# A change to a kernel

A Trainium2 kernel in raw Bass. Each change is traced through the code before it is run; then its result is given, and at the end why.

## The inputs

From the reference program:

~~~python
D_MODEL = 1024
BATCH = 1
SEQ = 256
DEPTH = 1
DEC_BATCH = 8
DEC_SEQ = 1
PAST_LEN = 1024
PAGE_SIZE = 128
ATT_HEADS = 8
ATT_HD = D_MODEL // ATT_HEADS
ATT_W = ATT_HEADS * ATT_HD
ROT_DIM = ATT_HD // 4
ROPE_THETA = 500000.0
MOBA_BLOCK = 256
MOBA_TOPK = 3
Q_BLOCK = 64
ML_HEADS = 4
ML_HD = D_MODEL // ML_HEADS
ML_W = ML_HEADS * ML_HD
ML_CHUNK = 64
EPS = 1e-6
SPLIT_SIZES = (ATT_W, ATT_W, ATT_W, ATT_W, ML_W, ML_W, ML_W, ML_W, ML_W, D_MODEL, D_MODEL, ML_HEADS, ML_HEADS)
PROJ_W = 4 * ATT_W + 5 * ML_W + 2 * D_MODEL + 2 * ML_HEADS
kernel_name = 'moba_mlstm_parallel_hybrid_step'
_drawn_inputs = setup_inputs
def setup_inputs(seed: int = 0) -> dict:
    key = jax.random.key(seed)
    ks = jax.random.split(key, 20)
    n_pages = PAST_LEN // PAGE_SIZE
    n_used = DEC_BATCH * n_pages
    n_pool = (n_used * 5) // 4
    nrm = jax.random.normal
    page_table = jax.random.permutation(ks[0], n_pool)[:n_used].reshape(DEC_BATCH, n_pages).astype(jnp.int32)
    b_gates = jnp.concatenate([0.1 * nrm(ks[1], (DEPTH, ML_HEADS)), 3.0 + 0.5 * nrm(ks[2], (DEPTH, ML_HEADS))], axis=-1)
    return {
        'x_prompt': nrm(ks[3], (BATCH, SEQ, D_MODEL), jnp.float32),
        'x_sample': nrm(ks[4], (DEC_BATCH, DEC_SEQ, D_MODEL), jnp.float32),
        'cache_k': nrm(ks[5], (DEPTH, n_pool, PAGE_SIZE, ATT_HEADS, ATT_HD), jnp.float32),
        'cache_v': nrm(ks[6], (DEPTH, n_pool, PAGE_SIZE, ATT_HEADS, ATT_HD), jnp.float32),
        'page_table': page_table,
        'state_mlstm_C': 0.05 * nrm(ks[7], (DEPTH, DEC_BATCH, ML_HEADS, ML_HD, ML_HD), jnp.float32),
        'state_mlstm_n': 0.1 * nrm(ks[8], (DEPTH, DEC_BATCH, ML_HEADS, ML_HD), jnp.float32),
        'state_mlstm_m': 0.5 * nrm(ks[9], (DEPTH, DEC_BATCH, ML_HEADS), jnp.float32),
        'norm_w': 1.0 + 0.02 * nrm(ks[10], (DEPTH, D_MODEL), jnp.float32),
        'w_in': nrm(ks[11], (DEPTH, D_MODEL, PROJ_W), jnp.float32) * D_MODEL ** -0.5,
        'b_gates': b_gates,
        'q_norm_w': 1.0 + 0.02 * nrm(ks[12], (DEPTH, ATT_HD), jnp.float32),
        'k_norm_w': 1.0 + 0.02 * nrm(ks[13], (DEPTH, ATT_HD), jnp.float32),
        'mh_norm_w': 1.0 + 0.02 * nrm(ks[14], (DEPTH, ML_HD), jnp.float32),
        'w_proj_attn': nrm(ks[15], (DEPTH, ATT_W, D_MODEL), jnp.float32) * ATT_W ** -0.5,
        'w_proj_mlstm': nrm(ks[16], (DEPTH, ML_W, D_MODEL), jnp.float32) * ML_W ** -0.5,
        'w_out': nrm(ks[17], (DEPTH, D_MODEL, D_MODEL), jnp.float32) * D_MODEL ** -0.5,
    }
def setup_inputs(seed=0):
    import zlib
    import numpy as np
    out = dict(_drawn_inputs(seed))
    spreads = {}
    factors = {'cache_k': 3.907,
     'cache_v': 3.163,
     'q_norm_w': 8.0,
     'k_norm_w': 7.568,
     'mh_norm_w': 23.896}
    for name, (base, spread) in spreads.items():
        noise = np.random.default_rng([zlib.crc32(name.encode()), seed]).standard_normal(out[name].shape)
        drawn = base * np.exp(spread * noise) if base else spread * noise
        out[name] = __import__('jax').numpy.asarray(drawn.astype(out[name].dtype))
    for name, factor in factors.items():
        out[name] = (out[name] * factor).astype(out[name].dtype)
    return out
~~~

## The kernel

This version passes the check below. Parts that the changes do not touch are left out, as marked.

~~~python
from contextlib import ExitStack
import numpy as np
import concourse.bass as bass
from concourse import mybir
F32 = mybir.dt.float32
F32R = mybir.dt.float32r
I32 = mybir.dt.int32
ALU = mybir.AluOpType
ACT = mybir.ActivationFunctionType
AX = mybir.AxisListType
ds = bass.ds
P = 128
D = 1024
SEQ = 256
NB = 8
T = SEQ + NB
KC = D // P
HEADS = 8
HD = 128
MH = 4
MHD = 256
EC = MHD // P
PAST = 1024
PAGE = 128
PAGES = PAST // PAGE
BLOCK = 256
PPB = BLOCK // PAGE
NBLK = PAST // BLOCK
TOPK = 3
ROT = HD // 4
THETA = 500000.0
EPS = 1e-6
SCALE = HD ** -0.5
BIG = 1e30
AQ, AK, AV, AZ, MQ, MK, MV, MO, MZ, GA, GM, GATES = (D * i for i in range(12))
GROUPS = [AK, MQ, MK, MV, AV, AZ, MO, MZ]
CHUNKS = 2 * len(GROUPS)
WRAW = 2
WSPLIT = 4
AHEAD = 3
LO = 32
KSLOTS = 4
VSLOTS = 4
CSLOTS = NB
OUTER = 3
JOBS = 4
C_ID, C_ONE, C_ROT, C_MASK, C_TRIT, C_COS, C_SIN, C_DEL, C_RANK, C_EPS, C_PICK, C_PICKB, C_END = (
    0, 128, 256, 384, 768, 896, 896 + T, 896 + 2 * T, 896 + 2 * T + 64, 896 + 2 * T + 96, 896 + 2 * T + 97, 896 + 2 * T + 113, 896 + 2 * T + 121)
VG = 4
VW = D // VG
VC = 32
BODY = JOBS * CHUNKS
LAST = BODY + 5 * KC
START, PERIOD = 1, 9
SUMS, SELECT, SHIFT, VALUES, TOTAL, GATHER, COLUMNS, OUT = 8, 9, 10, 11, 13, 18, 19, 20
def due(g, lag):
    b, left = divmod(g - START - lag, PERIOD)
    return b if left == 0 and 0 <= b < NB else None
def key_page(g):
    b, pg = divmod(g - START, PERIOD)
    return b * PAGES + pg if 0 <= b < NB and pg < PAGES else None
def value_pair(g):
    for p in range(PAGES // 2):
        b = due(g, VALUES + 2 * p)
        if b is not None:
            return b, p
    return None
class Chain:
    def __init__(self, eng, sem):
        self.eng, self.sem, self.n = eng, sem, 0
    def link(self, ins):
        self.n += 1
        ins.then_inc(self.sem, 1)
        self.eng.wait_ge(self.sem, self.n)
    def step(self, ins):
        self.n += 1
        ins.then_inc(self.sem, 1)
    def join(self):
        self.eng.wait_ge(self.sem, self.n)
def build(nc, a, o):
    ctx = ExitStack()
    with ctx:
        def sb(name, shape, dt=F32):
            return ctx.enter_context(nc.sbuf_tensor(name, shape, dt))
        def sem(name):
            return ctx.enter_context(nc.semaphore(name))
# ... lines 87 to 90 left out
        w2 = sb("w2", [P, WSPLIT, 2, KC, P], F32R)
        xn2 = sb("xn2", [P, 2, KC, T], F32R)
        kpages = sb("kpages", [P, KSLOTS, D])
        vpages = sb("vpages", [P, VSLOTS, D])
        qT = sb("qT", [P, HEADS, T])
        mlg = sb("mlg", [P, KC, T])
        rowbc = sb("rowbc", [P, 2 * SEQ])
        mvs2 = sb("mvs2", [LO + NB, MHD], F32R)
        eye2 = sb("eye2", [LO + NB, NB], F32R)
        nnat = sb("nnat", [NB, D])
        ptab = sb("ptab", [1, NB * PAGES], I32)
        qbc = sb("qbc", [P, 2, D])
        ctmp_at = nc.sbuf_base
# ... lines 104 to 116 left out
        sgm = nc.alloc_sbuf_tensor_at("sgm", [P, KC, T], F32, offset=sgm_at)
        zraw = sb("zraw", [P, 3, 2, T])
        k_nat = sb("k_nat", [P, 2, 256])
        v_nat = sb("v_nat", [P, 2, 256])
        mk_nat = sb("mk_nat", [P, 2, 256])
        mv_nat = sb("mv_nat", [P, 2, 256])
        mks = sb("mks", [NB, MHD])
        mvs = sb("mvs", [NB, MHD])
        att = sb("att", [P, 2, 384])
        pT = sb("pT", [P, 2, 384])
        decay = sb("decay", [P, 2, 384])
        floor = sb("floor", [P, 2, SEQ])
        hT = sb("hT", [P, 2, T])
        va = sb("va", [P, 2, 256])
        nnew = sb("nnew", [1, MHD])
        sco = sb("sco", [P, 2, PAGES, HEADS])
        prob = sb("prob", [P, 2, PAGES * HEADS + VC])
        mlg2_at = nc.sbuf_base
        mlg2 = sb("mlg2", [P, 2, KC, T], F32R)
        cslot = nc.alloc_sbuf_tensor_at("cslot", [P, CSLOTS, EC, MHD], F32, offset=mlg2_at)
        gsm = sb("gsm", [P, 2, 4, 32])
        mx = sb("mx", [P, 2, HEADS])
        gm = sb("gm", [P, 2, HEADS])
        gmax = sb("gmax", [P, NB, HEADS])
        lsum = sb("lsum", [P, NB, HEADS])
        accS = sb("accS", [P, NB, HEADS])
        accr = sb("accr", [P, VW])
# ... lines 144 to 148 left out
        wN = sb("wN", [NB, 3, MH])
# ... lines 150 to 163 left out
        pj = [ctx.enter_context(nc.psum_tensor(f"pj{i}", [P, 512], F32)) for i in range(2)]
        wk = [ctx.enter_context(nc.psum_tensor(f"wk{i}", [P, 512], F32)) for i in range(4)]
        pa = [ctx.enter_context(nc.psum_tensor(f"pa{i}", [P, 512], F32)) for i in range(2)]
# ... lines 167 to 174 left out
        triT = cst[:, C_TRIT:C_TRIT + P]
# ... lines 176 to 183 left out
        ones_w = ones
        rawT = sq
        wt, sw = decay[:, 0, :], decay[:, 1, :]
        emt, dn = floor[:, 0, :], floor[:, 1, :]
        cnew = va
        nso = vT[0:NB, 0, 0:MHD]
        probs = prob[:, :, 0:PAGES * HEADS].rearrange("p o (a h) -> p o a h", a=PAGES)
        gr = zraw[0:MH].rearrange("p a c t -> p (a c) t")
        epi = zraw[:, 0, :, :].rearrange("p c t -> p (c t)")[:, 0:512].rearrange("p (i n) -> p i n", i=8)
        xin = vpages[:, 0:3, :]
        wg = kpages[:, 3, 0:64].rearrange("p (k g) -> p k g", k=KC)
        xnT = mlg
        att2, mrg2 = xn2, mlg2
# ... lines 197 to 200 left out
        n_ps, n_ready = sem("n_ps"), sem("n_ready")
        row_put, row_load, q_put = sem("row_put"), sem("row_load"), sem("q_put")
# ... lines 203 to 210 left out
        dve_step, act_step = sem("dve_step"), sem("act_step")
# ... lines 212 to 215 left out
        x_scaled, xss, nt_ps, qs_ps, q_ready, qs_ready, boot_done = (
            sem("x_scaled"), sem("xss"), sem("nt_ps"), sem("qs_ps"), sem("q_ready"), sem("qs_ready"), sem("boot_done"))
        xhi_ready, xlo_ready = sem("xhi_ready"), sem("xlo_ready")
        proj, norm_ps, ktr_ps, mktr_ps, st_ps, mvtr_ps, g_ps, avtr_ps, den_ps, num_ps = (
            sem(n) for n in "proj norm_ps ktr_ps mktr_ps st_ps mvtr_ps g_ps avtr_ps den_ps num_ps".split())
        qc_ps, vbc_ps, cn_ps, l_ps, pv_ps, sc_ps, acct_ps, ptr_ps, pvh_ps, hst_ps, mln_ps = (
            sem(n) for n in "qc_ps vbc_ps cn_ps l_ps pv_ps sc_ps acct_ps ptr_ps pvh_ps hst_ps mln_ps".split())
        evac, rs_ready, w_ready, ctmp_ready, prob_ready, cn_ready, att_exp, sig_ready, pT_ready, sqh_ready, mrs_ready = (
            sem(n) for n in "evac rs_ready w_ready ctmp_ready prob_ready cn_ready att_exp sig_ready pT_ready sqh_ready mrs_ready".split())
        kT_ready, knat_ready, mk_ready, wl_ready, mv_ready, qm_ready, sw_ready, vnat_ready, g_read, mx_ready = (
            sem(n) for n in "kT_ready knat_ready mk_ready wl_ready mv_ready qm_ready sw_ready vnat_ready g_read mx_ready".split())
        va_ready, h_ready, pm_ready, c_ready, l_read, accr_ready, smax_ready, acc_ready, p_ready, qc_read, hs_ready, attg_ready, hst_read, hmo_ready, mlg_ready, nso_ready, silu_ready = (
            sem(n) for n in "va_ready h_ready pm_ready c_ready l_read accr_ready smax_ready acc_ready p_ready qc_read hs_ready attg_ready hst_read hmo_ready mlg_ready nso_ready silu_ready".split())
        mvlo_ready = sem("mvlo_ready")
        table_load, gmax_ready = sem("table_load"), sem("gmax_ready")
        st_k, st_v, st_c, st_n, st_ns, st_misc, st_y = (sem(n) for n in "st_k st_v st_c st_n st_ns st_misc st_y".split())
# ... lines 232 to 235 left out
        q_dram = nc.dram_tensor("q_dram", (NB, D), F32, kind="Internal").ap()
        rows_dram = nc.dram_tensor("rows_dram", (MH, 2 * SEQ), F32, kind="Internal").ap()
        w_in = a["w_in"][0].rearrange("(k p) n -> p k n", p=P)
        block = ctx.enter_context(nc.Block())
        BOOT_LOADS = 13
        @block.sync
        def _(sp):
            for t in range(2):
                sp.dma_start(xin[:, t, :], a["x_prompt"][0, t * P:(t + 1) * P, :]).then_inc(boot_x, 16)
            sp.dma_start(xin[0:NB, 2, :], a["x_sample"][:, 0, :]).then_inc(boot_x, 16)
            sp.dma_start(cst[:, :], a["consts"]).then_inc(boot, 16)
            sp.dma_start(cols[:, :], a["columns"]).then_inc(boot, 16)
            sp.dma_start(bg[:, :], a["gate_bias"]).then_inc(boot, 16)
            sp.dma_start(kpages[:, 3, 0:64], a["gate_weights"]).then_inc(boot, 16)
            sp.dma_start(nnat[:, :], a["state_mlstm_n"][0].rearrange("b h d -> b (h d)")).then_inc(boot, 16)
            sp.dma_start(mstate[:, :], a["state_mlstm_m"][0]).then_inc(boot, 16)
            def load_w(n, src):
                if n >= WRAW:
                    sp.wait_ge(wlo_ready, 2 * (n - WRAW + 1))
                sp.dma_start(wraw[:, n % WRAW], src).then_inc(wload[n % WRAW], 16)
            def load_states(j, bs):
                for b in bs:
                    if j:
                        sp.wait_ge(cstore[b], 16 * j)
                    sp.dma_start(cslot[:, b], a["state_mlstm_C"][0, b, j:j + 1, :, :].rearrange(
                        "o (c p) e -> p (o c) e", p=P)).then_inc(cload[b], 16)
            for n in range(4):
                load_w(n, w_in[:, :, AQ + 256 * n:AQ + 256 * (n + 1)])
            for j in range(JOBS):
                for k, g in enumerate(GROUPS):
                    load_w(4 + 8 * j + k, w_in[:, :, j * 256 + g:j * 256 + g + 256])
                    if k == 2:
                        load_states(j, (0, 1))
                    if k == 3:
                        load_states(j, (2, 3))
                    if k == 4:
                        load_states(j, (4, 5, 6, 7))
            late = [w_in[:, :, GA:GA + D], w_in[:, :, GM:GM + D]]
            late += [a[name][0].rearrange("(k p) n -> p k n", p=P) for name in ("w_proj_mlstm", "w_proj_attn", "w_out")]
            for m, view in enumerate(late):
                for q in range(4):
                    load_w(36 + 4 * m + q, view[:, :, q * 256:(q + 1) * 256])
                if m == 3:
                    sp.wait_ge(k_used, KSLOTS + NB * PAGES)
                    sp.wait_ge(nso_ready, JOBS)
                    for t in range(2):
                        sp.dma_start(xres[t], a["x_prompt"][0, t * P:(t + 1) * P, :]).then_inc(xres_load, 16)
                    sp.dma_start(xres[2], a["x_sample"][:, 0, :]).then_inc(xres_load, 16)
            for half in range(2):
                sp.wait_ge(ep_y, 4 * (half + 1))
                cut = slice(half * 512, (half + 1) * 512)
                for t in range(2):
                    sp.dma_start(o["y_p"][0, t * P:(t + 1) * P, cut], yout[:, t, cut]).then_inc(st_y, 16)
                sp.dma_start(o["y_s"][:, 0, cut], yout[0:NB, 2, cut]).then_inc(st_y, 16)
            sp.wait_ge(st_y, 96)
            sp.wait_ge(st_k, 16 * JOBS)
            sp.wait_ge(st_v, 16 * JOBS)
            sp.wait_ge(st_c, 16 * JOBS)
            sp.wait_ge(st_n, 16 * JOBS)
            sp.wait_ge(st_ns, 16 * JOBS)
            sp.wait_ge(st_misc, 16 * 4)
            for s in cstore:
                sp.wait_ge(s, 16 * JOBS)
        @block.gpsimd
        def _(pool):
            pool.dma_start(ptab[:, :], a["page_table"].rearrange("(o b) n -> o (b n)", o=1)).then_inc(table_load, 16)
            pool.wait_ge(table_load, 16)
            def page(cache, tile, s, used):
                phys = pool.value_load(ptab[0:1, ds(s, 1)], min_val=0, max_val=cache.shape[1] - 1)
                pool.wait_ge(used, s + 1)
                src = cache[0, ds(phys, 1)].rearrange("o t h d -> t (o h d)")
                return pool.dma_start(tile, src)
            def keys(s):
                page(a["cache_k"], kpages[:, s % KSLOTS, :], s, k_used).then_inc(kload[s % KSLOTS], 16)
            def values(s):
                page(a["cache_v"], vpages[:, s % VSLOTS, :], s, v_used).then_inc(vload[s % VSLOTS], 16)
            def queries(b):
                if b >= 2:
                    pool.wait_ge(k_used, KSLOTS + PAGES * (b - 1))
                pool.dma_start(qbc[:, b % 2, :], q_dram[b:b + 1, :].broadcast_to([P, D])).then_inc(qload[b % 2], 16)
            def decay_rows(j):
                if j:
                    pool.wait_ge(w_ready, j)
                pool.dma_start(rowbc[:, :], rows_dram[j:j + 1, :].broadcast_to([P, 2 * SEQ])).then_inc(row_load, 16)
            for s in range(KSLOTS):
                keys(s)
            for s in range(VSLOTS):
                values(s)
            pool.wait_ge(rows_ready, 1)
            pool.dma_start(rows_dram, rows[:, :, :].rearrange("p a t -> p (a t)")).then_inc(row_put, 16)
            pool.wait_ge(row_put, 16)
            decay_rows(0)
            pool.wait_ge(qs_ready, 2)
            pool.dma_start(q_dram, qs[:, :]).then_inc(q_put, 16)
            pool.wait_ge(q_put, 16)
            queries(0)
            queries(1)
            for g in range(LAST):
                s = key_page(g)
                if s is not None:
                    if s + KSLOTS < NB * PAGES:
                        keys(s + KSLOTS)
                    if s % PAGES == 0 and 2 <= s // PAGES + 1 < NB:
                        queries(s // PAGES + 1)
                b = due(g, SELECT)
                if b is not None:
                    pool.wait_ge(mx_ready, b + 1)
                    nc.gpsimd.partition_all_reduce(gm[:, b % 2, :], mx[:, b % 2, :], P, bass.bass_isa.ReduceOp.max).then_inc(gmax_ready, 1)
                pair = value_pair(g)
                if pair is not None:
                    for s in range(pair[0] * PAGES + 2 * pair[1] + VSLOTS, pair[0] * PAGES + 2 * pair[1] + VSLOTS + 2):
                        if s < NB * PAGES:
                            values(s)
                if g % CHUNKS == 4 and g // CHUNKS + 1 < JOBS:
                    decay_rows(g // CHUNKS + 1)
        @block.tensor
        def _(pe):
            mm = nc.tensor.matmul
            def tr(out, in_, rows_):
                return nc.tensor.transpose(out, in_, ident[0:rows_, 0:rows_])
# ... lines 356 to 373 left out
            def project(bank, n, src, parts=None):
                pe.wait_ge(whi_ready, n + 1)
                q = n % WSPLIT
                for k in range(KC):
                    if parts:
                        pe.wait_ge(parts, k + 1)
                    for g in range(2):
                        mm(bank[:, 0:T], w2[:, q, 0, k, :], src[:, g, k, :], start=(k == 0 and g == 0), stop=False)
                pe.wait_ge(wlo_ready, n + 1)
                for k in range(KC):
                    last = mm(bank[:, 0:T], w2[:, q, 1, k, :], src[:, 0, k, :], start=False, stop=(k == KC - 1))
                last.then_inc(proj, 1)
            def norm_sums(ss, ro, i, src):
                mm(ss[:, 0:T], ones, sq[:, i, :], start=True, stop=True)
                mm(ro[:, 0:T], rot, src, start=True, stop=True).then_inc(norm_ps, 1)
# ... lines 389 to 413 left out
            def query_rows(bank, first):
                for h in range(first, first + 4):
                    last = tr(bank[0:NB, (h - first) * P:(h - first + 1) * P], qT[:, h, SEQ:T], P)
                last.then_inc(qs_ps, 1)
# ... lines 418 to 596 left out
            def sample_tokens():
                pe.wait_ge(ep_dve, 1)
                pe.wait_ge(mrs_ready, JOBS + 1)
                mm(wk[0][:, 0:64], ones, epi[:, 0, :], start=True, stop=True)
                tr(wk[3][0:64, 0:P], kTs[:, :, :].rearrange("p h b -> p (h b)"), P)
                tr(wk[3][0:64, P:2 * P], vTs[:, :, :].rearrange("p h b -> p (h b)"), P).then_inc(ep_ps, 1)
            def y_rows(c):
                pe.wait_ge(yT_ready, c + 1)
                if c >= 4:
                    pe.wait_ge(ep_y, c - 3)
                for t in range(2):
                    tr(ybanks[c % 4][:, t * P:(t + 1) * P], yT[:, c % 2, t * P:(t + 1) * P], P)
                tr(ybanks[c % 4][0:NB, 2 * P:3 * P], yT[:, c % 2, SEQ:T], P).then_inc(y_ps, 1)
# ... lines 610 to 634 left out
        def _(act):
            A = nc.scalar.activation
# ... lines 637 to 641 left out
            for t in range(3):
                R = P if t < 2 else NB
# ... lines 644 to 646 left out
            def split_hi(n):
                pair = n // 2
                act.wait_ge(wload[pair % WRAW], 16 * (pair // WRAW + 1))
                if n >= WSPLIT:
                    act.wait_ge(proj, n + 1 - WSPLIT)
                A(w2[:, n % WSPLIT, 0], wraw[:, pair % WRAW, :, (n % 2) * P:(n % 2 + 1) * P], ACT.Copy).then_inc(whi_ready, 1)
# ... lines 653 to 667 left out
            def head_copy(n, dst, w, i):
                act.wait_ge(proj, n + 1)
                A(dst, pj[n % 2][:, 0:T], ACT.Copy, scale=w)
                A(sq[:, i, :], pj[n % 2][:, 0:T], ACT.Square).then_inc(evac, 1)
            def inv_rms(ss, dst, width):
                ch.link(A(dst, ss, ACT.Ln, scale=1.0 / width, bias=epsc))
                return A(dst, dst, ACT.Exp, scale=-0.5)
            for h in range(HEADS + 1):
# ... lines 676 to 684 left out
                if h == 6:
                    act.wait_ge(wN_in, 1)
                    A(wN[:, :, :], gN[:, 3:6, :], ACT.Exp).then_inc(wN_ready, 1)
                if h >= 1:
                    g = h - 1
# ... lines 690 to 692 left out
                    inv_rms(wk[2 * (g % 2)][:, 0:T], rs[:, g % 2, :], HD).then_inc(rs_ready, 1)
            act.dma_start(o["m_p"], gr[:, 4, SEQ - 1:SEQ]).then_inc(st_misc, 16)
            act.dma_start(o["m_s"][0], msnew[:, :]).then_inc(st_misc, 16)
            def outer_rows(j, pair):
                act.wait_ge(vbc_ps, 4 * j + pair + 1)
                for n in range(2):
                    b = 2 * pair + n
                    if NB * j + b >= OUTER:
                        act.wait_ge(c_ready, NB * j + b - OUTER + 1)
                    for d in range(EC):
                        last = A(ctmp[:, (NB * j + b) % OUTER, d, :], (wk[0], wk[3], wk[0], wk[2])[pair][:, n * MHD:(n + 1) * MHD], ACT.Copy,
                                 scale=kc[:, d, b:b + 1])
                    last.then_inc(ctmp_ready, 1)
            def store_states(j, bs):
                for b in bs:
                    act.wait_ge(c_ready, NB * j + b + 1)
                    act.dma_start(o["C_s"][0, b, j:j + 1, :, :].rearrange("o (c p) e -> p (o c) e", p=P), cslot[:, b]).then_inc(cstore[b], 16)
            def cache_probs(b):
                act.wait_ge(pm_ready, b + 1)
                A(probs[:, b % 2], probs[:, b % 2], ACT.Exp, scale=SCALE).then_inc(prob_ready, 1)
            def output_gate(j):
                act.wait_ge(evac, HEADS + (j + 1) * CHUNKS)
                A(zsig[:, 1], zraw[:, 1], ACT.Sigmoid).then_inc(sig_ready, 1)
                act.wait_ge(mln_ps, j + 1)
                act.wait_ge(kT_ready, 2 * j + 2)
                inv_rms(wk[3][:, 0:T], rs[:, 0, :], MHD).then_inc(mrs_ready, 1)
            for g in range(BODY):
                j, i = g // CHUNKS, g % CHUNKS
                n = HEADS + g
                split_hi(n + AHEAD)
                if i == 0 and j:
                    output_gate(j - 1)
                if i == 1:
                    act.wait_ge(wl_ready, j + 1)
                    act.wait_ge(h_ready, j)
                    u = [uT[:, t, j:j + 1] for t in range(2)]
                    A(wt[:, P:SEQ], rowbc[:, P:SEQ], ACT.Exp, bias=u[0])
                    A(emt, rowbc[:, SEQ:2 * SEQ], ACT.Exp)
                    A(wt[:, 0:P], wt[:, 0:P], ACT.Exp, bias=u[0])
                    A(wt[:, SEQ:384], wt[:, SEQ:384], ACT.Exp, bias=u[1]).then_inc(w_ready, 1)
                if i in (2, 4):
                    n2 = i // 2 - 1
                    act.wait_ge(mlg_ready, j)
                    act.wait_ge(norm_ps, HEADS + 2 * j + n2 + 1)
                    inv_rms(wk[2 * n2][:, 0:T], rs[:, n2, :], HD).then_inc(rs_ready, 1)
                if i in (6, 8):
                    n2 = i // 2 - 3
                    act.wait_ge(smax_ready, 2 * j + n2 + 1)
                    A(att[:, n2, 0:P], att[:, n2, 0:P], ACT.Exp, scale=SCALE, bias=nm[:, n2, 0:1], accum_out=rsum[:, n2, 0:1])
                    A(att[:, n2, P:384], att[:, n2, P:384], ACT.Exp, scale=SCALE, bias=nm[:, n2, 1:2],
                      accum_out=rsum[:, n2, 1:2]).then_inc(att_exp, 1)
                if i == 7:
                    act.wait_ge(mktr_ps, 2 * j + 1)
                    A(mk_nat[:, :, :].rearrange("p t c -> p (t c)"), wk[2][:, :], ACT.Copy).then_inc(mk_ready, 1)
                    act.wait_ge(mktr_ps, 2 * j + 2)
                    act.wait_ge(nso_ready, j)
                    A(mks[:, :], wk[3][0:NB, 0:MHD], ACT.Copy).then_inc(mk_ready, 1)
                if i == 8:
                    act.wait_ge(ktr_ps, j + 1)
                    act.wait_ge(st_k, 16 * j)
                    A(k_nat[:, :, :].rearrange("p t c -> p (t c)"), wk[0][:, :], ACT.Copy).then_inc(knat_ready, 1)
                if i == 9:
                    act.wait_ge(mvtr_ps, 2 * j + 1)
                    A(mv_nat[:, :, :].rearrange("p t c -> p (t c)"), wk[2][:, :], ACT.Copy).then_inc(mv_ready, 1)
                if i == 10:
                    act.wait_ge(mvtr_ps, 2 * j + 2)
                    act.wait_ge(n_ps, j + 1)
                    A(mvs[:, :], wk[3][0:NB, 0:MHD], ACT.Copy)
                    A(mvs2[0:NB, :], wk[3][0:NB, 0:MHD], ACT.Copy).then_inc(mv_ready, 1)
                    act.wait_ge(st_n, 16 * j)
                    A(nnew[:, :], wk[3][0:1, MHD:2 * MHD], ACT.Copy).then_inc(n_ready, 1)
                if i in (9, 11):
                    n2 = (i - 9) // 2
                    act.wait_ge(ptr_ps, 2 * j + n2 + 1)
                    A(pT[:, n2, :], wk[0][:, 0:384], ACT.Copy).then_inc(pT_ready, 1)
                if i == 11:
                    act.wait_ge(avtr_ps, j + 1)
                    act.wait_ge(st_v, 16 * j)
                    A(v_nat[:, :, :].rearrange("p t c -> p (t c)"), wk[2][:, :], ACT.Copy).then_inc(vnat_ready, 1)
                if i == 12:
                    outer_rows(j, 0)
                    act.wait_ge(cn_ps, j + 1)
                    A(cnew[:, :, :].rearrange("p c e -> p (c e)"), wk[2][:, :], ACT.Copy).then_inc(cn_ready, 1)
                if i in (13, 15):
                    outer_rows(j, i // 2 - 5 if i == 13 else 3)
                if i == 14:
                    act.wait_ge(evac, n)
                    A(zraw[:, 2], zraw[:, 2], ACT.Sigmoid).then_inc(sig_ready, 1)
                    A(zsig[:, 0], zraw[:, 0], ACT.Sigmoid).then_inc(sig_ready, 1)
                    outer_rows(j, 2)
                if i == 15:
# ... lines 784 to 787 left out
                    cache_probs(b)
                if i < 2:
                    head_copy(n, kT[:, i, :], qkw[:, 1:2], i)
                else:
                    if i == 8:
                        act.wait_ge(st_ns, 16 * j)
                    if g == 10:
                        act.wait_ge(st_misc, 32)
                        act.wait_ge(boot_done, 1)
                    dst = (mqT, mkT, rawT, vT)[i // 2 - 1][:, i % 2, :] if i < 10 else zraw[:, (0, 2, 1)[i // 2 - 5], i % 2, :]
                    act.wait_ge(proj, n + 1)
                    A(dst, pj[n % 2][:, 0:T], ACT.Copy, scale=MHD ** -0.5 if i // 2 == 2 else 1.0).then_inc(evac, 1)
                if i == 9:
                    act.wait_ge(knat_ready, j + 1)
                    act.dma_start(o["k_p"][:, j * 256:(j + 1) * 256].rearrange("(t p) c -> p t c", p=P), k_nat[:, :, :]).then_inc(st_k, 16)
                if i == 12:
                    act.wait_ge(vnat_ready, j + 1)
                    act.dma_start(o["v_p"][:, j * 256:(j + 1) * 256].rearrange("(t p) c -> p t c", p=P), v_nat[:, :, :]).then_inc(st_v, 16)
                if i == 13:
# ... lines 807 to 812 left out
                if i == 15:
                    store_states(j, (2, 3))
                    act.wait_ge(nso_ready, j + 1)
                    act.dma_start(o["n_s"][0, :, j:j + 1, :].rearrange("b o d -> b (o d)"), nso).then_inc(st_ns, 16)
                if i == 0 and j:
                    store_states(j - 1, (4, 5))
# ... lines 819 to 821 left out
            for i in range(5 * KC):
# ... lines 823 to 834 left out
                if i in (3, 5):
                    for s in cstore:
                        act.wait_ge(s, 16 * JOBS)
                    act.wait_ge(mlg_ready, JOBS)
                    part = slice(0, 4) if i == 3 else slice(4, 8)
# ... lines 840 to 868 left out
        def _(dve):
            V = nc.vector
            ch = Chain(dve, dve_step)
            dve.wait_ge(boot_x, 48)
            for t in range(3):
                R = P if t < 2 else NB
                dve.wait_ge(xss, t + 1)
                V.tensor_scalar(xin[0:R, t, :], xin[0:R, t, :], ssx[0:R, t, 2:3], None, ALU.mult).then_inc(x_scaled, 1)
            def split_lo(n):
                dve.wait_ge(whi_ready, n + 1)
                q, slot, half = n % WSPLIT, (n // 2) % WRAW, n % 2
                V.tensor_tensor(w2[:, q, 1], wraw[:, slot, :, half * P:(half + 1) * P], w2[:, q, 0], ALU.subtract).then_inc(wlo_ready, 1)
# ... lines 881 to 906 left out
            def rope_norm(x, r, ro, done):
                ch.step(V.tensor_tensor(hT[:, 0, :], ro[:, 0:T], sin, ALU.mult))
                ch.link(V.tensor_tensor(x, x, cos, ALU.mult))
                ch.link(V.tensor_tensor(x, x, hT[:, 0, :], ALU.add))
                V.tensor_tensor(x, x, r, ALU.mult).then_inc(done, 1)
            for h in range(HEADS):
# ... lines 913 to 937 left out
                if h == 6:
                    dve.wait_ge(wN_ready, 1)
                    V.tensor_tensor(gexp[:, :, :], wN[:, :, :].rearrange("p g h -> p (g h)").unsqueeze(2).broadcast_to([NB, 12, NB]),
                                    ident[0:NB, 0:NB].unsqueeze(1).broadcast_to([NB, 12, NB]), ALU.mult).then_inc(gexp_ready, 1)
            ch.step(V.tensor_copy(qTs[:, :, :], qT[:, :, SEQ:T]))
            dve.wait_ge(bcg_ps, 2)
# ... lines 944 to 949 left out
            def score_page(s):
                b, pg = s // PAGES, s % PAGES
                if pg == 0:
                    dve.wait_ge(qload[b % 2], 16 * (b // 2 + 1))
                dve.wait_ge(kload[s % KSLOTS], 16 * (s // KSLOTS + 1))
                for h in range(HEADS):
                    k = kpages[:, s % KSLOTS, h * HD:(h + 1) * HD]
                    last = V.tensor_tensor_reduce(k, k, qbc[:, b % 2, h * HD:(h + 1) * HD], 1.0, 0.0, ALU.mult, ALU.add,
                                                  sco[:, b % 2, pg, h:h + 1])
                last.then_inc(k_used, 1)
            def select(b):
                odd = b % 2
                g4, rk, cmp, cap = (gsm[:, odd, i, :].rearrange("p (n h) -> p n h", n=NBLK) for i in range(4))
                dve.wait_ge(g_ps, b + 1)
                V.tensor_reduce(g4, page_sums[odd].rearrange("p (n q h) -> p n h q", n=NBLK, q=PPB), AX.X, ALU.add).then_inc(g_read, 1)
                dve.wait_ge(g_read, b + 1)
                prev = rank0
                for k in range(1, NBLK):
                    n = NBLK - k
                    ch.link(V.tensor_tensor(cmp[:, 0:n], g4[:, 0:n], g4[:, k:NBLK], ALU.is_ge))
                    if k == 1:
                        ch.step(V.tensor_copy(rk[:, 0:1], prev[:, 0:1]))
                        ch.link(V.tensor_tensor(rk[:, k:NBLK], prev[:, k:NBLK], cmp[:, 0:n], ALU.add))
                    else:
                        ch.link(V.tensor_tensor(rk[:, k:NBLK], rk[:, k:NBLK], cmp[:, 0:n], ALU.add))
                    ch.link(V.tensor_tensor(rk[:, 0:n], rk[:, 0:n], cmp[:, 0:n], ALU.subtract))
                ch.link(V.tensor_scalar(cmp, rk, float(TOPK), 2 * BIG, ALU.is_lt, ALU.mult))
                ch.link(V.tensor_scalar(cap, cmp, -BIG, None, ALU.add))
                s4 = sco[:, odd].rearrange("p (n q) h -> p n q h", q=PPB)
                ch.link(V.tensor_tensor(s4, s4, cap.unsqueeze(2).broadcast_to([P, NBLK, PPB, HEADS]), ALU.min))
                V.tensor_reduce(mx[:, odd, :], sco[:, odd].rearrange("p a h -> p h a"), AX.X, ALU.max).then_inc(mx_ready, 1)
            def cache_side(g):
                s = key_page(g)
# ... lines 983 to 988 left out
                if b is not None:
# ... lines 990 to 994 left out
                    V.tensor_tensor(probs[:, b % 2], sco[:, b % 2],
                                    gm[:, b % 2, :].unsqueeze(1).broadcast_to([P, PAGES, HEADS]), ALU.subtract).then_inc(pm_ready, 1)
                b = due(g, TOTAL + 1)
                if b is not None:
# ... lines 999 to 1010 left out
            def keys_side(j, i):
# ... lines 1012 to 1033 left out
                if i == 10:
                    dve.wait_ge(evac, HEADS + j * CHUNKS + 10)
                    ch.step(V.tensor_copy(vTs[:, 2 * j:2 * j + 2, :], vT[:, :, SEQ:T]))
                if i == 14:
                    dve.wait_ge(sig_ready, 3 * j + 2)
                    V.tensor_tensor(zraw[:, 0], zraw[:, 0], zsig[:, 0], ALU.mult).then_inc(silu_ready, 1)
                    dve.wait_ge(silu_ready, j + 1)
                    ch.step(V.tensor_copy(qT[:, 2 * j:2 * j + 2, SEQ:T], zraw[:, 0, :, SEQ:T]))
                    for n in range(2):
                        dve.wait_ge(pvh_ps, j + 1)
                        V.tensor_tensor(qT[:, 2 * j + n, 0:SEQ], wk[1][:, n * SEQ:(n + 1) * SEQ],
                                        zraw[:, 0, n, 0:SEQ], ALU.mult).then_inc(attg_ready, 1)
            def new_states(j, bs):
                for b in bs:
                    dve.wait_ge(ctmp_ready, NB * j + b + 1)
                    V.scalar_tensor_tensor(out=cslot[:, b], in0=cslot[:, b], scalar=bcg[:, 0, j, b:b + 1],
                                           in1=ctmp[:, (NB * j + b) % OUTER], op0=ALU.mult, op1=ALU.add).then_inc(c_ready, 1)
            def states_side(j, i):
                if i == 0:
                    dve.wait_ge(row_load, 16 * (j + 1))
                    dve.wait_ge(n_ps, j)
                    ch.step(V.tensor_tensor(wt[:, 0:P], rowbc[:, 0:P], triT, ALU.add))
                    V.tensor_tensor(wt[:, SEQ:384], rowbc[:, P:SEQ], triT, ALU.add).then_inc(wl_ready, 1)
                if i == 6:
                    dve.wait_ge(evac, HEADS + j * CHUNKS + 6)
                    for half in range(NB // VG):
                        ch.step(V.tensor_copy(qmask[:, :, ds(half * (VG * VC + 1), VG, step=VC)], mqT[:, :, SEQ + half * VG:SEQ + (half + 1) * VG]))
                    ch.step(V.tensor_tensor(qprod[:, 0], nT[:, j, :, :], mqT[:, :, SEQ:T], ALU.mult))
                    ch.step(V.tensor_tensor(kc[:, :, :], mkT[:, :, SEQ:T], bcg[:, 1, j, :].unsqueeze(1).broadcast_to([P, EC, NB]), ALU.mult))
                    V.tensor_tensor(qprod[:, 1], mkT[:, :, SEQ:T], mqT[:, :, SEQ:T], ALU.mult).then_inc(qm_ready, 1)
                if i == 8:
                    dve.wait_ge(st_ps, j + 1)
                    dve.wait_ge(w_ready, j + 1)
                    V.tensor_tensor(sw, wk[3][:, 0:384], wt, ALU.mult).then_inc(sw_ready, 1)
                if i == 9:
                    dve.wait_ge(qc_ps, j + 1)
# ... lines 1070 to 1081 left out
                    ch.step(V.scalar_tensor_tensor(out=sst[:, 2], in0=sst[:, 1], scalar=-1.0, in1=sst[:, 2], op0=ALU.mult, op1=ALU.max))
                    V.tensor_scalar(va[:, 1, :], mv_nat[:, 1, :], wt[:, 383:384], None, ALU.mult).then_inc(va_ready, 1)
                    ch.join()
                    ch.link(V.reciprocal(sst[:, 2], sst[:, 2]))
                    ch.step(V.tensor_tensor(sst[:, 3], w_old, sst[:, 2], ALU.mult))
                    ch.step(V.tensor_tensor(sst[:, 4], sst[:, 0], sst[:, 2], ALU.mult))
                if i == 10:
                    dve.wait_ge(mv_ready, 2 * j + 2)
                    V.tensor_tensor(mvs2[LO:LO + NB, :], mvs[:, :], mvs2[0:NB, :], ALU.subtract).then_inc(mvlo_ready, 1)
                if i == 11:
                    dve.wait_ge(den_ps, j + 1)
                    ch.link(V.tensor_tensor(dn, wk[3][:, 0:SEQ], emt, ALU.max))
                    ch.link(V.scalar_tensor_tensor(out=dn, in0=wk[3][:, 0:SEQ], scalar=-1.0, in1=dn, op0=ALU.mult, op1=ALU.max))
                    ch.link(V.reciprocal(dn, dn))
                    dve.wait_ge(num_ps, j + 1)
                    V.tensor_tensor(hT[:, :, 0:SEQ], wk[1][:, :].rearrange("p (e t) -> p e t", e=EC),
                                    dn.unsqueeze(1).broadcast_to([P, EC, SEQ]), ALU.mult).then_inc(h_ready, 1)
                    by_sample = [sst[:, x].unsqueeze(1).broadcast_to([P, EC, NB]) for x in (3, 4)]
                    dve.wait_ge(hst_ps, j + 1)
                    V.tensor_tensor(hT[:, :, SEQ:T], state_out.rearrange("p (e b) -> p e b", e=EC), by_sample[0],
                                    ALU.mult).then_inc(hst_read, 1)
                    ch.link(V.tensor_tensor(svt[:, :, :], rawT[:, :, SEQ:T], by_sample[1], ALU.mult))
                    dve.wait_ge(hst_read, j + 1)
                    ch.step(V.tensor_tensor(hT[:, :, SEQ:T], hT[:, :, SEQ:T], svt[:, :, :], ALU.add))
                if i == 12:
                    new_states(j, (0, 1))
                if i == 13:
                    new_states(j, (2, 3))
                    dve.wait_ge(avtr_ps, j + 1)
                    ch.link(V.tensor_scalar(nso, mks[:, :], wN[:, 1, j:j + 1], None, ALU.mult))
                    V.scalar_tensor_tensor(out=nso, in0=nnat[:, j * MHD:(j + 1) * MHD], scalar=wN[:, 0, j:j + 1], in1=nso,
                                           op0=ALU.mult, op1=ALU.add).then_inc(nso_ready, 1)
                if i == 14:
                    dve.wait_ge(sig_ready, 3 * j + 1)
                    ch.join()
                    V.tensor_tensor(hT[:, :, :], hT[:, :, :], zraw[:, 2], ALU.mult).then_inc(hmo_ready, 1)
                if i == 15:
                    new_states(j, (4, 5))
            def round_end(j):
                new_states(j, (6, 7))
                dve.wait_ge(sig_ready, 3 * j + 3)
                ch.step(V.tensor_tensor(zraw[:, 1], zraw[:, 1], zsig[:, 1], ALU.mult))
                dve.wait_ge(mrs_ready, j + 2)
                dve.wait_ge(hmo_ready, j + 1)
                for e in range(EC):
                    ch.step(V.scalar_tensor_tensor(out=hT[:, e, :], in0=hT[:, e, :], scalar=mhw[:, e:e + 1], in1=rs[:, 0, :],
                                                   op0=ALU.mult, op1=ALU.mult))
                ch.join()
                V.tensor_tensor(mlg[:, 2 * j:2 * j + 2, :], hT[:, :, :], zraw[:, 1], ALU.mult).then_inc(mlg_ready, 1)
            for g in range(BODY):
                j, i = g // CHUNKS, g % CHUNKS
# ... lines 1133 to 1138 left out
            E = [epi[:, i, :].rearrange("p (h b) -> p h b", h=HEADS) for i in range(8)]
            hb = "p b h -> p h b"
            def token_scores():
                dve.wait_ge(ep_ps, 1)
                ch.link(V.tensor_copy(E[1], wk[0][:, 0:64].rearrange("p (h b) -> p h b", h=HEADS)))
                ch.link(V.tensor_tensor(E[2], E[1], gmax[:, :, :].rearrange(hb), ALU.max))
                ch.step(V.tensor_tensor(E[4], gmax[:, :, :].rearrange(hb), E[2], ALU.subtract))
                ch.link(V.tensor_tensor(E[5], E[1], E[2], ALU.subtract))
                dve.sem_inc(ep_dve, 2)
            def merged_samples():
                dve.wait_ge(ep_act, 1)
                ch.link(V.tensor_tensor(E[6], lsum[:, :, :].rearrange(hb), E[4], ALU.mult))
                ch.link(V.tensor_tensor(E[6], E[6], E[5], ALU.add))
                ch.link(V.reciprocal(E[6], E[6]))
                ch.step(V.tensor_tensor(E[7], accS[:, :, :].rearrange(hb), E[4], ALU.mult))
                ch.link(V.tensor_tensor(E[3], vTs[:, :, :], E[5], ALU.mult))
                ch.link(V.tensor_tensor(E[7], E[7], E[3], ALU.add))
                ch.link(V.tensor_tensor(E[7], E[7], E[6], ALU.mult))
                ch.link(V.tensor_tensor(qT[:, :, SEQ:T], qT[:, :, SEQ:T], E[7], ALU.mult))
                ch.link(V.tensor_copy(att2[:, 0, :, SEQ:T], qT[:, :, SEQ:T]))
                V.tensor_tensor(att2[:, 1, :, SEQ:T], qT[:, :, SEQ:T], att2[:, 0, :, SEQ:T], ALU.subtract).then_inc(a2_lo, 1)
            banks = [pj[0], pj[1], wk[1], wk[2]]
            for i in range(5 * KC + 1):
# ... lines 1162 to 1194 left out
                if i > 4 * KC:
# ... lines 1196 to 1199 left out
                    for t in range(3):
                        M = P if t < 2 else NB
# ... lines 1202 to 1232 left out
_INS = ["x_prompt", "x_sample", "cache_k", "cache_v", "page_table", "state_mlstm_C", "state_mlstm_n", "state_mlstm_m",
        "w_in", "w_proj_attn", "w_proj_mlstm", "w_out"]
_OUTS = [("y_p", (1, SEQ, D)), ("y_s", (NB, 1, D)), ("k_p", (SEQ, D)), ("v_p", (SEQ, D)),
# ... lines 1236 to 1238 left out
def kernel(**inputs):
# ... lines 1240 to 1243 left out
    for name in _INS:
        x = np.ascontiguousarray(inputs[name])
        arrays[f"in_{name}"] = x
        a[name] = nc.dram_tensor(f"in_{name}", x.shape, mybir.dt.from_np(x.dtype), kind="ExternalInput").ap()
    def cols(name):
        return np.ascontiguousarray(inputs[name]).reshape(-1, P).T
# ... lines 1250 to 1256 left out
    for name, x in laid_out.items():
        x = np.ascontiguousarray(x)
        arrays[f"in_{name}"] = x
        a[name] = nc.dram_tensor(f"in_{name}", x.shape, F32, kind="ExternalInput").ap()
    for name, shape in _OUTS:
        o[name] = nc.dram_tensor(f"out_{name}", shape, F32, kind="ExternalOutput").ap()
# ... lines 1263 to 1270 left out
~~~

## The check

Each version is built for the chip and then run in the instruction-level simulator with its race detector on. The run must end, and the outputs must be finite and agree with the reference within bounds. A version can fail by a data race, a semaphore race, a deadlock, NaN or inf, wrong values, a read of memory that it has not written, or a refusal by the build. The simulator fills memory that was never written with NaN and refuses most reads of bytes that still belong to an earlier tile.

## Change 1, to the kernel above

~~~diff
--- before.py
+++ after.py
@@ -35,7 +35,7 @@
 AQ, AK, AV, AZ, MQ, MK, MV, MO, MZ, GA, GM, GATES = (D * i for i in range(12))
 GROUPS = [AK, MQ, MK, MV, AV, AZ, MO, MZ]
 CHUNKS = 2 * len(GROUPS)
-WRAW = 2
+WRAW = 3
 WSPLIT = 4
 AHEAD = 3
 LO = 32
@@ -94,7 +94,6 @@
         vpages = sb("vpages", [P, VSLOTS, D])
         qT = sb("qT", [P, HEADS, T])
         mlg = sb("mlg", [P, KC, T])
-        rowbc = sb("rowbc", [P, 2 * SEQ])
         mvs2 = sb("mvs2", [LO + NB, MHD], F32R)
         eye2 = sb("eye2", [LO + NB, NB], F32R)
         nnat = sb("nnat", [NB, D])
@@ -120,8 +119,6 @@
         v_nat = sb("v_nat", [P, 2, 256])
         mk_nat = sb("mk_nat", [P, 2, 256])
         mv_nat = sb("mv_nat", [P, 2, 256])
-        mks = sb("mks", [NB, MHD])
-        mvs = sb("mvs", [NB, MHD])
         att = sb("att", [P, 2, 384])
         pT = sb("pT", [P, 2, 384])
         decay = sb("decay", [P, 2, 384])
@@ -134,7 +131,7 @@
         mlg2_at = nc.sbuf_base
         mlg2 = sb("mlg2", [P, 2, KC, T], F32R)
         cslot = nc.alloc_sbuf_tensor_at("cslot", [P, CSLOTS, EC, MHD], F32, offset=mlg2_at)
-        gsm = sb("gsm", [P, 2, 4, 32])
+        gsm = sb("gsm", [P, 4, 32])
         mx = sb("mx", [P, 2, HEADS])
         gm = sb("gm", [P, 2, HEADS])
         gmax = sb("gmax", [P, NB, HEADS])
@@ -187,6 +184,7 @@
         emt, dn = floor[:, 0, :], floor[:, 1, :]
         cnew = va
         nso = vT[0:NB, 0, 0:MHD]
+        mks, mvs = zraw[0:NB, 1, 0, 0:MHD], zraw[0:NB, 2, 0, 0:MHD]
         probs = prob[:, :, 0:PAGES * HEADS].rearrange("p o (a h) -> p o a h", a=PAGES)
         gr = zraw[0:MH].rearrange("p a c t -> p (a c) t")
         epi = zraw[:, 0, :, :].rearrange("p c t -> p (c t)")[:, 0:512].rearrange("p (i n) -> p i n", i=8)
@@ -315,8 +313,11 @@
                 pool.dma_start(qbc[:, b % 2, :], q_dram[b:b + 1, :].broadcast_to([P, D])).then_inc(qload[b % 2], 16)
             def decay_rows(j):
                 if j:
-                    pool.wait_ge(w_ready, j)
-                pool.dma_start(rowbc[:, :], rows_dram[j:j + 1, :].broadcast_to([P, 2 * SEQ])).then_inc(row_load, 16)
+                    pool.wait_ge(n_ps, j)
+                    pool.wait_ge(va_ready, j)
+                    pool.wait_ge(h_ready, j)
+                pool.dma_start(wt[:, 0:SEQ], rows_dram[j:j + 1, 0:SEQ].broadcast_to([P, SEQ])).then_inc(row_load, 16)
+                pool.dma_start(emt, rows_dram[j:j + 1, SEQ:2 * SEQ].broadcast_to([P, SEQ])).then_inc(row_load, 16)
             for s in range(KSLOTS):
                 keys(s)
             for s in range(VSLOTS):
@@ -346,7 +347,7 @@
                     for s in range(pair[0] * PAGES + 2 * pair[1] + VSLOTS, pair[0] * PAGES + 2 * pair[1] + VSLOTS + 2):
                         if s < NB * PAGES:
                             values(s)
-                if g % CHUNKS == 4 and g // CHUNKS + 1 < JOBS:
+                if g % CHUNKS == 13 and g // CHUNKS + 1 < JOBS:
                     decay_rows(g // CHUNKS + 1)
         @block.tensor
         def _(pe):
@@ -719,16 +720,13 @@
             for g in range(BODY):
                 j, i = g // CHUNKS, g % CHUNKS
                 n = HEADS + g
-                split_hi(n + AHEAD)
                 if i == 0 and j:
                     output_gate(j - 1)
                 if i == 1:
                     act.wait_ge(wl_ready, j + 1)
-                    act.wait_ge(h_ready, j)
                     u = [uT[:, t, j:j + 1] for t in range(2)]
-                    A(wt[:, P:SEQ], rowbc[:, P:SEQ], ACT.Exp, bias=u[0])
-                    A(emt, rowbc[:, SEQ:2 * SEQ], ACT.Exp)
-                    A(wt[:, 0:P], wt[:, 0:P], ACT.Exp, bias=u[0])
+                    A(emt, emt, ACT.Exp)
+                    A(wt[:, 0:SEQ], wt[:, 0:SEQ], ACT.Exp, bias=u[0])
                     A(wt[:, SEQ:384], wt[:, SEQ:384], ACT.Exp, bias=u[1]).then_inc(w_ready, 1)
                 if i in (2, 4):
                     n2 = i // 2 - 1
@@ -741,12 +739,16 @@
                     A(att[:, n2, 0:P], att[:, n2, 0:P], ACT.Exp, scale=SCALE, bias=nm[:, n2, 0:1], accum_out=rsum[:, n2, 0:1])
                     A(att[:, n2, P:384], att[:, n2, P:384], ACT.Exp, scale=SCALE, bias=nm[:, n2, 1:2],
                       accum_out=rsum[:, n2, 1:2]).then_inc(att_exp, 1)
+                if g == 7:
+                    act.wait_ge(st_misc, 32)
+                    act.wait_ge(boot_done, 1)
                 if i == 7:
                     act.wait_ge(mktr_ps, 2 * j + 1)
                     A(mk_nat[:, :, :].rearrange("p t c -> p (t c)"), wk[2][:, :], ACT.Copy).then_inc(mk_ready, 1)
                     act.wait_ge(mktr_ps, 2 * j + 2)
                     act.wait_ge(nso_ready, j)
-                    A(mks[:, :], wk[3][0:NB, 0:MHD], ACT.Copy).then_inc(mk_ready, 1)
+                    act.wait_ge(mlg_ready, j)
+                    A(mks, wk[3][0:NB, 0:MHD], ACT.Copy).then_inc(mk_ready, 1)
                 if i == 8:
                     act.wait_ge(ktr_ps, j + 1)
                     act.wait_ge(st_k, 16 * j)
@@ -757,7 +759,7 @@
                 if i == 10:
                     act.wait_ge(mvtr_ps, 2 * j + 2)
                     act.wait_ge(n_ps, j + 1)
-                    A(mvs[:, :], wk[3][0:NB, 0:MHD], ACT.Copy)
+                    A(mvs, wk[3][0:NB, 0:MHD], ACT.Copy)
                     A(mvs2[0:NB, :], wk[3][0:NB, 0:MHD], ACT.Copy).then_inc(mv_ready, 1)
                     act.wait_ge(st_n, 16 * j)
                     A(nnew[:, :], wk[3][0:1, MHD:2 * MHD], ACT.Copy).then_inc(n_ready, 1)
@@ -791,12 +793,10 @@
                 else:
                     if i == 8:
                         act.wait_ge(st_ns, 16 * j)
-                    if g == 10:
-                        act.wait_ge(st_misc, 32)
-                        act.wait_ge(boot_done, 1)
                     dst = (mqT, mkT, rawT, vT)[i // 2 - 1][:, i % 2, :] if i < 10 else zraw[:, (0, 2, 1)[i // 2 - 5], i % 2, :]
                     act.wait_ge(proj, n + 1)
                     A(dst, pj[n % 2][:, 0:T], ACT.Copy, scale=MHD ** -0.5 if i // 2 == 2 else 1.0).then_inc(evac, 1)
+                split_hi(n + AHEAD)
                 if i == 9:
                     act.wait_ge(knat_ready, j + 1)
                     act.dma_start(o["k_p"][:, j * 256:(j + 1) * 256].rearrange("(t p) c -> p t c", p=P), k_nat[:, :, :]).then_inc(st_k, 16)
@@ -959,7 +959,7 @@
                 last.then_inc(k_used, 1)
             def select(b):
                 odd = b % 2
-                g4, rk, cmp, cap = (gsm[:, odd, i, :].rearrange("p (n h) -> p n h", n=NBLK) for i in range(4))
+                g4, rk, cmp, cap = (gsm[:, i, :].rearrange("p (n h) -> p n h", n=NBLK) for i in range(4))
                 dve.wait_ge(g_ps, b + 1)
                 V.tensor_reduce(g4, page_sums[odd].rearrange("p (n q h) -> p n h q", n=NBLK, q=PPB), AX.X, ALU.add).then_inc(g_read, 1)
                 dve.wait_ge(g_read, b + 1)
@@ -1050,10 +1050,9 @@
                                            in1=ctmp[:, (NB * j + b) % OUTER], op0=ALU.mult, op1=ALU.add).then_inc(c_ready, 1)
             def states_side(j, i):
                 if i == 0:
-                    dve.wait_ge(row_load, 16 * (j + 1))
-                    dve.wait_ge(n_ps, j)
-                    ch.step(V.tensor_tensor(wt[:, 0:P], rowbc[:, 0:P], triT, ALU.add))
-                    V.tensor_tensor(wt[:, SEQ:384], rowbc[:, P:SEQ], triT, ALU.add).then_inc(wl_ready, 1)
+                    dve.wait_ge(row_load, 32 * (j + 1))
+                    ch.step(V.tensor_tensor(wt[:, 0:P], wt[:, 0:P], triT, ALU.add))
+                    V.tensor_tensor(wt[:, SEQ:384], wt[:, P:SEQ], triT, ALU.add).then_inc(wl_ready, 1)
                 if i == 6:
                     dve.wait_ge(evac, HEADS + j * CHUNKS + 6)
                     for half in range(NB // VG):
@@ -1087,7 +1086,7 @@
                     ch.step(V.tensor_tensor(sst[:, 4], sst[:, 0], sst[:, 2], ALU.mult))
                 if i == 10:
                     dve.wait_ge(mv_ready, 2 * j + 2)
-                    V.tensor_tensor(mvs2[LO:LO + NB, :], mvs[:, :], mvs2[0:NB, :], ALU.subtract).then_inc(mvlo_ready, 1)
+                    V.tensor_tensor(mvs2[LO:LO + NB, :], mvs, mvs2[0:NB, :], ALU.subtract).then_inc(mvlo_ready, 1)
                 if i == 11:
                     dve.wait_ge(den_ps, j + 1)
                     ch.link(V.tensor_tensor(dn, wk[3][:, 0:SEQ], emt, ALU.max))
@@ -1108,7 +1107,7 @@
                 if i == 13:
                     new_states(j, (2, 3))
                     dve.wait_ge(avtr_ps, j + 1)
-                    ch.link(V.tensor_scalar(nso, mks[:, :], wN[:, 1, j:j + 1], None, ALU.mult))
+                    ch.link(V.tensor_scalar(nso, mks, wN[:, 1, j:j + 1], None, ALU.mult))
                     V.scalar_tensor_tensor(out=nso, in0=nnat[:, j * MHD:(j + 1) * MHD], scalar=wN[:, 0, j:j + 1], in1=nso,
                                            op0=ALU.mult, op1=ALU.add).then_inc(nso_ready, 1)
                 if i == 14:
~~~

### Trace

1. Hunks in order.
- `WRAW` goes from 2 to 3: `wraw`, `wload` and the waits in `load_w` and `split_hi`.
- `rowbc`, `mks` and `mvs` lose their own SBUF. `gsm` loses its odd/even copy.
- `mks` becomes `zraw[0:NB, 1, 0, 0:MHD]`; `mvs` becomes `zraw[0:NB, 2, 0, 0:MHD]`.
- `decay_rows` now loads into `wt[:, 0:SEQ]` and `emt` with two DMAs on `row_load`. Its waits become `n_ps`, `va_ready`, `h_ready`, and it is issued at g % 16 == 13 instead of 4.
- ScalarE: `split_hi` moves from the start of an iteration to after the evacuation. The i == 1 exponentials run in place and lose the `h_ready` wait. The `st_misc`/`boot_done` waits move from g == 10 to g == 7. `mlg_ready` is added before the `mks` copy.
- VectorE: `select` uses one `gsm`; i == 0 waits `row_load` 32 * (j + 1) and drops `n_ps`; `mks`/`mvs` reads are renamed.

2. `WRAW = 3`. `load_w(3)` waits `wlo_ready` 2, which frees pair 0. `load_w(12)` waits 20, so pair 9, in the same slot 0, is split. `split_hi` waits `wload[pair % 3]` at 16 * (pair // 3 + 1): pair 12 waits 80, the fifth load of slot 0. The counts agree. One more slot of KC * 256 * 4 = 8192 bytes comes in, while 2048 + 1024 + 1024 + 512 bytes go out, so growth is 3584 bytes. The declarations of `wraw` and several others are left out, so the total cannot be formed.

3. Does the decay load overwrite live `wt` or `emt`? For job 1, at pool g = 13, the waits are `n_ps` 1, `va_ready` 1 and `h_ready` 1. The last visible `wt` readers are `sw` (i == 8) and `va` (i == 9), both on VectorE before the `va_ready` increment, plus PE's use that `n_ps` covers. ScalarE and VectorE queues are strict FIFO by the Trainium skill's PSUM page. `emt` is last read in the first i == 11 link, before `h_ready`. The first `va` line is left out; with one increment per job the count fits.

4. Do the loads land before use? Each job adds 2 * 16, and VectorE waits 32, 64, 96, 128. Only the full total meets each wait, matching the DMA page's rule that only full counts mean landed data. ScalarE's in-place exponentials follow `wl_ready`, which follows `row_load`. `wt[:, SEQ:384]` is rewritten after `row_load`, which follows `n_ps`, so the dropped VectorE wait is covered through the pool. The dropped `h_ready` on ScalarE is covered the same way.

5. Could the pool block at g = 13? It needs VectorE through i == 11 and PE's `n_ps`. Pages for those iterations were queued earlier, and the next job's i == 0 comes later. No cycle shows.

6. `gsm` single. Each `select` runs on VectorE alone, and every read of `cap`, `rk` and `cmp` is linked before the next b. Closed.

7. `mvs` in `zraw[.., 2, 0]`. It is written at ScalarE i == 10. The previous job's last reader is the `hmo_ready` multiply, which precedes `mlg_ready` j, awaited at i == 7. VectorE reads it at i == 10 and raises `mvlo_ready`. ScalarE overwrites the row at i == 12, after `outer_rows(j, 0)` waits `vbc_ps`. The PE broadcast that consumes `mvs2` is left out, but it is the evident waiter on `mvlo_ready`. Start partitions are 0 and 0, so the two-input quadrant rule holds.

8. `mks` at its write, i == 7. `gr` shares these bytes at boot; the g == 7 waits for `st_misc` 32 and `boot_done` come first. `round_end` reads `zraw[:, 1]` before `mlg_ready` j. The write side is closed.

9. `mks` at its end of life. VectorE reads it at i == 13: after `new_states(j, (2, 3))` and `avtr_ps`, `V.tensor_scalar(nso, mks, ...)`. ScalarE writes the same bytes at i == 14: (14 // 2 - 5) = 2 selects `zraw[:, 1, 0, :]`. Does a wait put that write after the read? At j = 0, n = 22, ScalarE's waits at i == 14 are:
- `evac` n, its own count;
- `vbc_ps` 3, from PE;
- in `outer_rows(0, 2)`, `c_ready` 4 - 3 + 1 = 2 and 5 - 3 + 1 = 3;
- `proj` 23.

`c_ready` 3 proves only that state b = 2 is finished. VectorE still has b = 3 and then the `nso` read ahead of it. `nso_ready` j + 1 is awaited by ScalarE only at i == 15, after the write. With its own buffer `mks` was rewritten only at the next i == 7, behind `nso_ready` j; the new alias shortens that lifetime and adds no wait.

10. Can `proj` 23 carry the order? PE's project(22) waits `whi_ready` 23 and `wlo_ready` 23. `split_hi(22)` is issued at ScalarE g = 11. The place of `split_lo(22)` in VectorE's loop is left out; with the same lookahead of 3 it falls at g = 11, two iterations before the read. PE's iteration body is left out too. The cache schedule gives no tie at g = 14: SUMS falls at g = 9, 18, 27, and SHIFT for b = 0 at g = 11. So nothing printed orders the pair in job 0.

11. `split_hi` at the end of the iteration. At i == 15 ScalarE's `outer_rows(j, 3)` waits `c_ready` 8j + 5, state b = 4, which VectorE makes in its own i == 15. If VectorE began that iteration with `split_lo(n + 3)`, it would wait for `whi_ready` n + 4, now raised only after that point, and the two would block each other. If `split_lo` stands at the iteration's end, or looks less far ahead, there is no cycle. Those lines are left out, so this stays possible only.

12. Weighing. The decay loads, the counts, `mvs` and `gsm` close on printed lines. Two places stay open: the unseen place of `split_lo` after the `split_hi` move, and the `mks` overwrite at i == 14, where in job 0 every printed wait stops short of the `nso` read. The second rests on visible code, so it ranks first. The forecast is a data race between ScalarE's write of `zraw[:, 1, 0, :]` and VectorE's read of `mks`, with a hang as the lesser alternative.

Verdict before the run: it fails with a data race (chance of passing: 36 in 100).

### Result

The version failed with a data race.

~~~text
RaceCondition: Single-core race (core 0)
WRITE(zraw) without proper synchronization with prior op READ(zraw) which is DVE instruction #350, but this WRITE is only synchronized with DVE instructions through #348.
Prior Instruction I-7978 : DVE TensorScalarPtr wait:S[avtr_ps]>=1 out=[dt.float32@vT_set:[[528, 8], [1, 256]]] in=[dt.float32@zraw_set+528:[[1584, 8], [1, 256]], dt.float32@wN_set+4:[[12, 8], [1, 1]]] op0=AluOpType.mult reverse0=False op1=AluOpType.bypass reverse1=False apply_transpose=False is_tensor_scalar_addr=False is_scalar_tensor_tensor=False is_tensor_tensor_scan=False negate_second_output=False  update:S[dve_step]++1
Current Instruction I-6669 : ACT Activation wait:S[proj]>=23 out=[dt.float32@zraw_set+528:[[1584, 128], [1, 264]]] in=[dt.float32@pj0_set:[[512, 128], [1, 264]], 0, 1, 0] func=ActivationFunctionType.Copy  update:S[evac]++1
~~~

## Trying a fix

Step 9 found it: DVE #350 is the `nso` read of `mks`, ACT I-6669 the i == 14 evacuation (`proj` 23), and ScalarE's order reaches only #348. ScalarE needs `nso_ready` j + 1 before that write; `mvs`, overwritten earlier at i == 12, raised no message.

~~~diff
--- before.py
+++ after.py
@@ -783,4 +783,5 @@
                     A(zsig[:, 0], zraw[:, 0], ACT.Sigmoid).then_inc(sig_ready, 1)
                     outer_rows(j, 2)
+                    act.wait_ge(nso_ready, j + 1)
                 if i == 15:
                     act.wait_ge(hmo_ready, j + 1)
~~~

`nso_ready` follows the linked `mks` read, so the write is ordered after it in every job. `outer_rows(j, 2)` already waits until VectorE is inside i == 13; what VectorE still awaits there, `ctmp_ready` and `avtr_ps`, ScalarE has already produced or passed, so no cycle arises. The main risk is what the race hid: the moved `split_hi` may block against `split_lo` at i == 15, and later jobs test the decay loads for the first time. Chance of passing: 77 in 100.

The patched version passed the check.

The wait cures the race, in simulation; the patched version was not run on a chip. It gives up ScalarE's overlap of the i == 14 evacuation with VectorE's `nso` pair and makes the i == 15 wait redundant. Placing it just before the `proj` wait would do as well. "later jobs test the decay loads for the first time": job 0's loads had already run; the first use of a reload, in job 1, was still to come.

## Why change 1 failed

The rule is in the architecture page of the Trainium skill: engines run in parallel, and unsynchronised access to one memory is a real hazard. A separate `mks` buffer kept ScalarE's evacuations off these bytes, so the late `nso_ready` wait was enough; the view took that away. A chip could compute `nso` from overwritten values (not run).

The trace in hindsight. Step 9 decided it, and it holds.

Step 10 leaned on left-out lines for the place of `split_lo(22)`; the message settles that no hidden tie covered the read. Step 7 guessed the PE reader of `mvs2`, whose line is not printed; the patched version keeps the `mvs` view and shows no race, so the order that step needed is there.

Step 11's doubt about a hang from the moved `split_hi` was left open. The patched version keeps `split_hi(n + AHEAD)` after the evacuation and runs to the end, so there is no hang.

Step 12 is wrong that the decay loads and `mvs` close on printed lines. Step 3 also needs PE's use of `wt`, the `n_ps` increment and the first `va` line, and step 7 needs the PE reader of `mvs2`; all of these are left out.

To carry over. When a buffer becomes a view of another tensor, list every access to the shared bytes and check that each write, through the host or the view, is ordered after the earlier uses of what it overwrites, by its own wait, by an explicit drain or through a chain of other waits; here the existing `nso_ready` wait came only at i == 15, after the host's write at i == 14.
